# A change to a kernel

A Trainium2 kernel in raw Bass. Each change is traced through the code before it is run; then its result is given, and at the end why.

## The inputs

From the reference program:

~~~python
D_MODEL = 1024
BATCH = 1
SEQ = 1024
DEPTH = 1
DEC_BATCH = 8
DEC_SEQ = 4
PAST_LEN = 4096
PAGE_SIZE = 128
MIX_WIDTH = D_MODEL
NSA_WIDTH = MIX_WIDTH // 2
POOL_WIDTH = MIX_WIDTH - NSA_WIDTH
HEAD_DIM = 64
N_HEADS = NSA_WIDTH // HEAD_DIM
N_KV_HEADS = 2
GROUP = N_HEADS // N_KV_HEADS
ROPE_DIM = HEAD_DIM // 4
ROPE_THETA = 500000.0
CMP_BLOCK = 32
CMP_STRIDE = 16
CMP_HIDDEN = 256
SLC_BLOCK = 64
TOPK_BLOCKS = 16
WINDOW = 512
Q_BLOCK = 128
POOL_WINDOWS = (2, 4, 8, 16)
POOL_GROUP_WIDTH = POOL_WIDTH // len(POOL_WINDOWS)
POOL_STATE = max(POOL_WINDOWS) - 1
D_FF = 2816
RMS_EPS = 1e-6
FORCE_SCORE = 1e4
NEG_INF = -1e30
ATTN_SCALE = HEAD_DIM ** -0.5
KV_WIDTH = 2 * N_KV_HEADS * HEAD_DIM
OFF_KV_CMP = NSA_WIDTH
OFF_KV_SLC = OFF_KV_CMP + KV_WIDTH
OFF_KV_WIN = OFF_KV_SLC + KV_WIDTH
OFF_GATE = OFF_KV_WIN + KV_WIDTH
OFF_POOL = OFF_GATE + 3 * N_HEADS
IN_WIDTH = OFF_POOL + POOL_WIDTH
kernel_name = 'nsa_pool_macaron_hybrid_step'
~~~

The reference program's inputs, by name, type and shape:

~~~text
x_prompt: float32 [1, 1024, 1024]
x_sample: float32 [8, 4, 1024]
cache_kv_cmp: float32 [1, 320, 128, 2, 2, 64]
cache_kv_slc: float32 [1, 320, 128, 2, 2, 64]
page_table: int32 [8, 32]
state_kv_win: float32 [1, 8, 512, 2, 2, 64]
state_pool: float32 [1, 8, 15, 512]
n_ffn1: float32 [1, 1024]
w_ffn1_gate: float32 [1, 1024, 2816]
w_ffn1_up: float32 [1, 1024, 2816]
w_ffn1_down: float32 [1, 2816, 1024]
n_mix: float32 [1, 1024]
w_in: float32 [1, 1024, 1816]
w_cmp_k1: float32 [1, 2048, 256]
w_cmp_k2: float32 [1, 256, 64]
pe_cmp_k: float32 [1, 32, 64]
w_cmp_v1: float32 [1, 2048, 256]
w_cmp_v2: float32 [1, 256, 64]
pe_cmp_v: float32 [1, 32, 64]
w_pool: float32 [1, 4, 128, 128]
pool_scale: float32 [1, 512]
w_out: float32 [1, 1024, 1024]
n_ffn2: float32 [1, 1024]
w_ffn2_gate: float32 [1, 1024, 2816]
w_ffn2_up: float32 [1, 1024, 2816]
w_ffn2_down: float32 [1, 2816, 1024]
n_final: float32 [1024]
~~~

## The kernel

This version passes the check below. Parts that the changes do not touch are left out, as marked.

~~~python
from contextlib import ExitStack
import numpy as np
import concourse.bass as bass
from concourse import mybir
F32 = mybir.dt.float32
F32R = mybir.dt.float32r
I32 = mybir.dt.int32
ACT = mybir.ActivationFunctionType
ALU = mybir.AluOpType
AX = mybir.AxisListType
P = 128
BANK = 512
D_MODEL, SEQ, DEC_BATCH, DEC_SEQ = 1024, 1024, 8, 4
LOWS_AHEAD = 3
PAST_LEN, PAGE, WINDOW = 4096, 128, 512
N_SAMPLE = DEC_BATCH * DEC_SEQ
T = SEQ + N_SAMPLE
CHUNKS = 3
CH = T // CHUNKS
KT = D_MODEL // P
TT = SEQ // P + 1
D_FF = 2816
FT = D_FF // P
HD, N_HEADS, N_KV, GROUP = 64, 8, 2, 4
NSA_WIDTH, POOL_WIDTH, KV_WIDTH = 512, 512, 256
OFF_CMP, OFF_SLC, OFF_WIN, OFF_GATE = 512, 768, 1024, 1280
OFF_POOL = OFF_GATE + 3 * N_HEADS
IN_WIDTH = OFF_POOL + POOL_WIDTH
CMP_STRIDE, CMP_HIDDEN, CMP_BLOCK = 16, 256, 32
SLC_BLOCK = 64
POOL_WINDOWS = (2, 4, 8, 16)
POOL_STATE = 15
SCALE = HD ** -0.5
EPS = 1e-6
NEG = -1e30
class Order:
    def __init__(self, sem):
        self.sem, self.n = sem, 0
    def did(self, instruction):
        instruction.then_inc(self.sem, 1)
        self.n += 1
        return instruction
    def wait(self, engine):
        engine.wait_ge(self.sem, self.n)
class Mem:
    def __init__(self, nc):
        self.nc, self.serial, self.stage_sems, self.ended_sems = nc, 0, [], []
    def sem(self, name):
        self.stage_sems.append(self.lasting_sem(name))
        return self.stage_sems[-1]
# ... lines 51 to 62 left out
    def sb(self, stack, name, shape, dt=F32, side=None):
        self.serial += 1
        return stack.enter_context(self.nc.sbuf_tensor(f"{name}_{self.serial}", shape, dt, side=side))
    def ps(self, stack, name, shape=(P, BANK)):
        self.serial += 1
        return stack.enter_context(self.nc.psum_tensor(f"{name}_{self.serial}", list(shape), F32))
def product3(pe, out, w_hi, w_lo, x_hi, x_lo, first, last, onto=False):
# ... lines 70 to 75 left out
    def __init__(self, mem, scope, late_scope, K, name, side=None, lasting=False, folded=(), bare=False):
        self.K, self.folded = K, folded
        self.gain = mem.sb(scope, name + "_gain", [P, KT], side=side)
        self.inv = None if bare else mem.sb(scope, name + "_inv", [P, T], side=side)
        self.var = None if bare else mem.sb(late_scope, name + "_var", [P, CH], side=side)[:]
        self.tmp = self.sq = None
        sem = mem.lasting_sem if lasting else mem.sem
        self.gain_in = sem(name + "_gain_in")
        self.sq_done = sem(name + "_sq_done")
        self.sum_done = sem(name + "_sum_done")
        self.var_done = sem(name + "_var_done")
        self.root_done = sem(name + "_root_done")
        self.hi_done = sem(name + "_hi_done")
        self.lo_done = sem(name + "_lo_done")
        self.fold_step, self.fold_done = sem(name + "_fold_step"), sem(name + "_fold_done")
        self.step = Order(sem(name + "_dve_step"))
# ... lines 92 to 95 left out
    def square(self, act, xT, c):
        for k in range(0, KT, KT // 2):
            if c:
                act.wait_ge(self.sum_done, 2 * c if c - 1 in self.folded else 2 * c - 1 + (k > 0))
            act.activation(self.sq[:, k:k + KT // 2], xT[:, k:k + KT // 2, chunk(c)],
                           ACT.Square).then_inc(self.sq_done, 1)
# ... lines 102 to 106 left out
    def root(self, act, c):
        act.wait_ge(self.var_done, c + 1)
        act.activation(self.inv[:, chunk(c)], self.var_of(c), ACT.Sqrt).then_inc(self.root_done, 1)
    def folds(self, c):
        return len([n for n in self.folded if n <= c])
    def fold(self, dve, c):
        dve.wait_ge(self.sq_done, 2 * c + 2)
        dve.tensor_tensor(self.sq[:, 0:KT // 2], self.sq[:, 0:KT // 2], self.sq[:, KT // 2:KT],
                          ALU.add).then_inc(self.fold_step, 1)
        dve.wait_ge(self.fold_step, self.folds(c))
        dve.tensor_tensor(self.sq[:, 0:KT // 4], self.sq[:, 0:KT // 4], self.sq[:, KT // 4:KT // 2],
                          ALU.add).then_inc(self.fold_done, 1)
    def total(self, pe, bank, c):
        if c:
            pe.wait_ge(self.var_done, c)
        if c in self.folded:
            pe.wait_ge(self.fold_done, self.folds(c))
            for k in range(KT // 4):
                pe.matmul(bank[:, 0:CH], self.K["ones"][:], self.sq[:, k, :], start=(k == 0),
                          stop=(k == KT // 4 - 1)).then_inc(self.sum_done, 1)
            return
        for k in range(KT):
            if k % (KT // 2) == 0:
                pe.wait_ge(self.sq_done, 2 * c + (k > 0) + 1)
            mm = pe.matmul(bank[:, 0:CH], self.K["ones"][:], self.sq[:, k, :], start=(k == 0), stop=(k == KT - 1))
            if k % (KT // 2) == KT // 2 - 1:
                mm.then_inc(self.sum_done, 1)
    def low(self, dve, xT, h_hi, h_lo, c, ks=range(KT)):
# ... lines 135 to 139 left out
    def mean_square(self, dve, bank, c):
        dve.wait_ge(self.sum_done, 2 * c + 2)
        self.step.wait(dve)
        dve.tensor_scalar(self.var_of(c), bank[:, 0:CH], 1.0 / D_MODEL, EPS, ALU.mult, ALU.add).then_inc(self.var_done, 1)
    def invert(self, dve, c):
        step, inv = self.step, self.inv[:, chunk(c)]
        dve.wait_ge(self.var_done, c + 1)
        dve.wait_ge(self.root_done, c + 1)
        step.did(dve.reciprocal(inv, inv))
        step.wait(dve)
        step.did(dve.tensor_tensor(self.tmp[:], inv, inv, ALU.mult))
        step.wait(dve)
        step.did(dve.scalar_tensor_tensor(self.tmp[:], self.tmp[:], -0.5, self.var_of(c), ALU.mult, ALU.mult))
        step.wait(dve)
        step.did(dve.scalar_tensor_tensor(inv, self.tmp[:], 1.5, inv, ALU.add, ALU.mult))
        step.wait(dve)
class FinishRows:
    def __init__(self, mem, scope, K, xT, gain_row, y_prompt, y_sample):
        self.K, self.xT, self.gain_row, self.targets = K, xT, gain_row, (y_prompt, y_sample)
        self.gain = mem.sb(scope, "fin_gain", [P, D_MODEL])
        self.junk = mem.sb(scope, "fin_junk", [P, D_MODEL])
        self.sums, self.var, self.inv, self.tmp = [mem.sb(scope, "fin_" + name, [P, TT])
                                                   for name in ("sums", "var", "inv", "tmp")]
        self.gain_in, self.turned = mem.sem("fin_gain_in"), mem.sem("fin_turned")
        self.summed, self.var_done, self.root_done = (mem.sem("fin_summed"), mem.sem("fin_var_done"),
                                                      mem.sem("fin_root_done"))
        self.inv_ready, self.scaled = mem.sem("fin_inv_ready"), mem.sem("fin_scaled")
        self.left_done, self.right_done = mem.sem("fin_left_done"), mem.sem("fin_right_done")
        self.out_sem = [mem.sem(f"fin_out{i}") for i in range(TT)]
        self.step = Order(mem.sem("fin_dve_step"))
    def use(self, pairs_of_banks, rows):
        self.banks, self.y = pairs_of_banks, rows
    def rows_of(self, t):
        return P if t < TT - 1 else N_SAMPLE
# ... lines 174 to 187 left out
        for sem in self.out_sem:
# ... lines 189 to 198 left out
    def square(self, act, t):
        n = self.rows_of(t)
        act.wait_ge(self.turned, t + 1)
        if t:
            act.wait_ge(self.summed, t)
        act.activation(self.junk[0:n, :], self.banks[t][0:n, :], ACT.Square, scale=D_MODEL ** -0.5,
                       accum_out=self.sums[0:n, t:t + 1]).then_inc(self.summed, 1)
    def root(self, act, t):
        n = self.rows_of(t)
        act.wait_ge(self.var_done, t + 1)
        act.activation(self.inv[0:n, t:t + 1], self.var[0:n, t:t + 1], ACT.Sqrt).then_inc(self.root_done, 1)
    def scale_right(self, act, t):
        n, y = self.rows_of(t), self.y[t]
        act.wait_ge(self.inv_ready, t + 1)
        act.activation(y[0:n, BANK:D_MODEL], self.banks[t][0:n, BANK:D_MODEL], ACT.Copy,
                       scale=self.inv[0:n, t:t + 1]).then_inc(self.scaled, 1)
    def gain_right(self, pool, t):
        n, y = self.rows_of(t), self.y[t]
        pool.wait_ge(self.scaled, self.rights(t) + 1)
        pool.tensor_tensor(y[0:n, BANK:D_MODEL], y[0:n, BANK:D_MODEL], self.gain[0:n, BANK:D_MODEL],
                           ALU.mult).then_inc(self.right_done, 1)
    def mean_square(self, dve, t):
        n = self.rows_of(t)
        dve.wait_ge(self.summed, t + 1)
        dve.tensor_scalar(self.var[0:n, t:t + 1], self.sums[0:n, t:t + 1], EPS, None, ALU.add).then_inc(self.var_done, 1)
    def invert_and_left(self, dve, t):
        n, y, step = self.rows_of(t), self.y[t], self.step
        var, inv, tmp = [x[0:n, t:t + 1] for x in (self.var, self.inv, self.tmp)]
        dve.wait_ge(self.var_done, t + 1)
        dve.wait_ge(self.root_done, t + 1)
        step.did(dve.reciprocal(inv, inv))
        step.wait(dve)
        step.did(dve.scalar_tensor_tensor(tmp, inv, inv, var, ALU.mult, ALU.mult))
        step.wait(dve)
        step.did(dve.tensor_scalar(tmp, tmp, -0.5, 1.5, ALU.mult, ALU.add))
        step.wait(dve)
        dve.tensor_tensor(inv, inv, tmp, ALU.mult).then_inc(self.inv_ready, 1)
        dve.wait_ge(self.inv_ready, t + 1)
# ... lines 237 to 242 stand in the diff
    KH = KT // 2
    EVENTS = 11
# ... lines 245 to 251 left out
    DOWNS = KT * CHUNKS
# ... lines 253 to 255 left out
    wd_v = w_down.rearrange("(f p) n -> p f n", p=P)
    def order_of(q):
# ... lines 258 to 265 stand in the diff
        inv = norm.inv
        if finish:
            with ExitStack() as fin_scope:
                gain_row, y_prompt, y_sample, others_stored = finish
                fin = FinishRows(mem, fin_scope, K, xT, gain_row, y_prompt, y_sample)
# ... lines 271 to 277 stand in the diff
            last_sum = mem.sb(landing, name + "_last_sum", [P, KH, CH])
        last_lo = mem.sb(scope, name + "_last_lo", [P, KH, CH], F32R)
        last_hi = mem.sb(scope, name + "_last_hi", [P, KH, CH], F32R)
        with ExitStack() as after:
            next_sq = mem.sb(after, name + "_next_sq", [P, KT, CH])
        s_hi = mem.sb(scope, name + "_s_hi", [P, KT, CH], F32R)
        s_lo = mem.sb(scope, name + "_s_lo", [P, KT, CH], F32R)
        wd_hi = mem.sb(scope, name + "_wd_hi", [P, 2, D_MODEL], F32R)
        w_sum = mem.sb(scope, name + "_w_sum", [P, 2, KH, P])
        if not prepared:
            gu_raw = mem.sb(scope, name + "_gu_raw", [P, 2, KT, P])
        spare_temp = None
        if ahead:
            flat_w = next_w[:].rearrange("p k n -> p (k n)")
            wd_raw = flat_w[:, 0:2 * D_MODEL].rearrange("p (s n) -> p s n", s=2)
            spare_temp = flat_w[:, 2 * D_MODEL:2 * D_MODEL + CH]
            wd_lo = wd_lo[:, 0:2 * D_MODEL].rearrange("p (s n) -> p s n", s=2)
        else:
            with ExitStack() as landing:
                wd_raw = mem.sb(landing, name + "_wd_raw", [P, 2, D_MODEL])[:]
            wd_lo = mem.sb(scope, name + "_wd_lo", [P, 2, D_MODEL], F32R)[:]
        base, fifth, far, near = [mem.sb(scope, f"{name}_{part}", [P, CH])[:] for part in ("base", "fifth", "far", "near")]
# ... lines 300 to 312 stand in the diff
                                          mem.sem(name + "_w_lo_done"))
        scaled, b_made, b_hi_done, b_lo_done = (mem.sem(name + "_scaled"), mem.sem(name + "_b_made"),
# ... lines 315 to 324 left out
        gate_scaled = [mem.sem(f"{name}_gate_scaled{c}") for c in range(CHUNKS)]
        silu_done = [mem.sem(f"{name}_silu_done{c}") for c in range(CHUNKS)]
        silu_scaled = [mem.sem(f"{name}_silu_scaled{c}") for c in range(CHUNKS)]
        act_done = [mem.sem(f"{name}_act_done{c}") for c in range(CHUNKS)]
        a_hi_done = [mem.sem(f"{name}_a_hi_done{c}") for c in range(CHUNKS)]
        a_ready = [mem.sem(f"{name}_a_ready{c}") for c in range(CHUNKS)]
# ... lines 331 to 363 left out
        with nc.Block() as block:
# ... lines 365 to 376 left out
            def _(sp):
# ... lines 378 to 407 left out
                if ahead:
# ... lines 409 to 411 left out
                    sp.dma_start(next_load[0], next_load[1]).then_inc(next_landed, 16)
                    sp.wait_ge(next_norm.gain_in, 16)
            @block.scalar
            def _(act):
                def high_w(v, i):
# ... lines 417 to 423 left out
                    act.activation(w_hi[:, n % 4], form(i), ACT.Copy).then_inc(w_hi_done, 1)
                def scale(i, c, k0):
                    whole = operand(i)[0]
                    act.wait_ge(norm.gain_in, 16)
                    for k in range(KH):
                        last = act.activation(whole[:, k], xT[:, k0 + k, chunk(c)], ACT.Copy,
                                              scale=norm.gain[:, k0 + k:k0 + k + 1])
                    last.then_inc(scaled, 1)
                def high_b(i, count):
                    act.wait_ge(b_made, count)
                    whole, high, _ = operand(i)
                    act.activation(high, whole, ACT.Copy).then_inc(b_hi_done, 1)
                def high_s(k0):
                    for k in range(k0, k0 + KH):
                        act.activation(s_hi[:, k], xT[:, k, chunk(2)], ACT.Copy,
                                       scale=norm.gain[:, k:k + 1]).then_inc(s_hi_done, 1)
                def silu(g, c):
                    act.wait_ge(gate_scaled[c], g + 1)
                    act.activation(gate_of[c], gate_of[c], ACT.Silu).then_inc(silu_done[c], 1)
                def high_a(g, c):
                    act.wait_ge(act_done[c], g + 1)
                    if g >= 2:
# ... lines 446 to 477 stand in the diff
                silu(0, 2)
# ... lines 479 to 481 left out
                if not prepared:
                    scale(1, 0, 0)
                scale(2, 1, KH)
                high_b(1, 1)
                silu(1, 1)
                silu(1, 0)
# ... lines 488 to 490 left out
                act.activation(wd_hi[:], wd_raw, ACT.Copy).then_inc(wd_hi_done, 1)
# ... lines 492 to 500 left out
                for g in range(2, FT):
                    act.wait_ge(product_done, event(g, 1))
                    act.wait_ge(act_done[0], g)
                    act.activation(base, bank_1, ACT.Copy).then_inc(first_copied, 1)
# ... lines 505 to 507 left out
                    act.activation(fifth, bank_5, ACT.Copy).then_inc(fifth_copied, 1)
# ... lines 509 to 557 left out
            def _(dve):
# ... lines 559 to 577 left out
                def made_from(out, other, c, k0):
                    for k in range(KH):
                        made = dve.scalar_tensor_tensor(operand(out)[0][:, k], xT[:, k0 + k, chunk(c)],
# ... lines 581 to 583 left out
                def low_b(i):
                    whole, high, low = operand(i)
                    dve.wait_ge(b_hi_done, HIGH_ORDER.index(i) + 1)
                    dve.wait_ge(b_made, READ_BY[i])
                    dve.tensor_tensor(low, whole, high.bitcast(F32), ALU.subtract).then_inc(b_lo_done, 1)
                def low_s(k0):
                    for k in range(k0, k0 + KH):
                        dve.wait_ge(s_hi_done, k + 1)
                        dve.scalar_tensor_tensor(s_lo[:, k], xT[:, k, chunk(2)], norm.gain[:, k:k + 1],
                                                 s_hi[:, k].bitcast(F32), ALU.mult, ALU.subtract).then_inc(s_lo_done, 1)
                def rescale(g, c):
                    dve.wait_ge(silu_done[c], g + 1)
                    dve.tensor_tensor(gate_of[c], gate_of[c], inv[:, chunk(c)], ALU.mult).then_inc(silu_scaled[c], 1)
                def activate(g, c, up, ready, count):
                    dve.wait_ge(silu_scaled[c], g + 1)
                    dve.wait_ge(ready, count)
                    dve.tensor_tensor(gate_of[c], gate_of[c], up, ALU.mult).then_inc(act_done[c], 1)
# ... lines 601 to 604 left out
                def update(q, n):
                    c, m = order_of(q)[n // KT], n % KT
                    dve.wait_ge(down_done, DOWNS * q + n + 1)
                    dve.scalar_tensor_tensor(xT[:, m, chunk(c)], down_bank[n % 4], 0.5, xT[:, m, chunk(c)],
                                             ALU.mult, ALU.add).then_inc(down_free, 1)
                    return c, m
                def plain_gate(g, c, bank, count):
# ... lines 612 to 614 left out
                    dve.tensor_tensor(gate_of[c], bank, inv[:, chunk(c)], ALU.mult).then_inc(gate_scaled[c], 1)
                def down_low(q):
                    dve.wait_ge(wd_hi_done, q + 1)
                    dve.tensor_tensor(wd_lo, wd_raw, wd_hi[:].bitcast(F32), ALU.subtract).then_inc(wd_split, 1)
# ... lines 619 to 657 stand in the diff
                    low_w(1, 0)
                    low_w(1, 4)
                    rescale(0, 2)
# ... lines 661 to 664 left out
                def second_tile():
                    if not prepared:
# ... lines 667 to 799 left out
            def _(pe):
# ... lines 801 to 822 left out
                def first_tile():
                    for c in range(CHUNKS):
                        for j, bank in enumerate(((bank_1, bank_5, bank_gate)[c], (bank_6, bank_7, bank_up)[c])):
                            for k in range(KT):
                                slot, part = 2 * j + k // KH, k % KH
                                if c == 0 and part == 0:
# ... lines 829 to 833 left out
                                high, low = ((s_hi[:, k, :], s_lo[:, k, :]) if c == 2 else
                                             (h_hi[:, k, chunk(c)], h_lo[:, k, chunk(c)]))
# ... lines 836 to 843 stand in the diff
                        pe.wait_ge(w_lo_done, 4 + slot + 1)
                        for c in (1, 0, 2):
# ... lines 846 to 848 left out
                            for part in range(KH):
                                k = KH * half + part
                                high, low = ((s_hi[:, k, :], s_lo[:, k, :]) if c == 2 else
                                             (h_hi[:, k, chunk(c)], h_lo[:, k, chunk(c)]))
                                mm = product3(pe, bank, w_hi[:, slot, part, :], w_lo[:, slot, part, :], high, low,
# ... lines 854 to 856 left out
                def tile(g):
                    q, first = g // 2, g % 2 == 0
# ... lines 859 to 892 left out
                def turn(c, m):
# ... lines 894 to 898 left out
                        pe.wait_ge(act_done[2], FT)
                    pe.wait_ge(down_free, DOWNS * (PAIRS - 1) + KT * -(-(t + 1) * P // CH))
# ... lines 901 to 909 stand in the diff
                        tile(2 * q + 1)
                    else:
                        first_tile()
                        second_tile()
                    pe.wait_ge(wd_split, q + 1)
                    if q == 0:
                        pe.wait_ge(norm.var_done, CHUNKS)
                    for n in range(DOWNS):
                        c, m = order_of(q)[n // KT], n % KT
                        if m == 0:
                            pe.wait_ge(a_ready[c], 2 * q + 2)
                        if n >= 4:
# ... lines 922 to 946 left out
def stage_compress_prompt(nc, mem, K, packed, w1_first, w1_second, w2, bias, kc_out, vc_out, constants, narrow,
# ... lines 948 to 951 left out
    NF = CMP_HIDDEN // P
    UNITS = KT // 2
    with ExitStack() as scope:
# ... lines 955 to 962 left out
        rows = [mem.sb(scope, f"cp_rows{j}", [P, CMP_HIDDEN]) for j in range(2)]
        hidden = [mem.sb(scope, f"cp_hidden{j}", [P, NF, N_KV, N]) for j in range(2)]
        banks = [mem.ps(scope, f"cp_turn{i}") for i in range(UNITS)]
# ... lines 966 to 969 left out
        constants_landed, zeroed = mem.sem("cp_constants_landed"), mem.sem("cp_zeroed")
# ... lines 971 to 977 left out
        with nc.Block() as block:
# ... lines 979 to 990 left out
            def _(act):
                def high_w1(j, q):
                    part = (slice(None), slice(None), slice(2 * q, 2 * q + 2))
# ... lines 994 to 1016 left out
            def _(dve):
                def low_w1(j, q):
                    dve.wait_ge(w_hi_done, UNITS * j + q + 1)
                    part = (slice(None), slice(None), slice(2 * q, 2 * q + 2))
# ... lines 1021 to 1042 left out
            def _(pe):
# ... lines 1044 to 1092 left out
                pe.wait_ge(zeroed, 1)
                hidden_of(0, after_first)
                hidden_of(1, after_second)
# ... lines 1096 to 1102 stand in the diff
    SLOTS = CMP_BLOCK // CMP_STRIDE
    NF = CMP_HIDDEN // P
    UNITS = 2 * KT
    RING, AHEAD, XRING = 3, 2, 4
# ... lines 1107 to 1133 left out
    with ExitStack() as scope:
        raw = trunk[:].rearrange("p k t -> p (k t)")[:, 0:2 * ROW].rearrange("p (h n) -> p h n", h=2)
        with ExitStack() as x_scope:
            x_in = [mem.sb(x_scope, f"cs_x_in{i}", [P, D_MODEL]) for i in range(XRING)]
# ... lines 1138 to 1141 left out
        rows_of = mem.sb(scope, "cs_rows_of", [P, 2, NS], I32)
        packed = [mem.sb(scope, f"cs_packed{i}", [P, N_KV, CMP_STRIDE, HD]) for i in range(4)]
        w1_hi = [mem.sb(scope, f"cs_w1_hi{j}", [P, 3, KT, CMP_HIDDEN], F32R) for j in range(2)]
        with ExitStack() as landing:
            whole = [mem.sb(landing, f"cs_w1_whole{j}", [P, 3, KT, CMP_HIDDEN]) for j in range(2)]
# ... lines 1147 to 1149 left out
        x = [mem.sb(scope, f"cs_x{i}", [P, 3, WIDTH + 2]) for i in range(RING)]
        x_hi = [mem.sb(scope, f"cs_x_hi{i}", [P, 3, WIDTH + 2], F32R) for i in range(RING)]
# ... lines 1152 to 1157 stand in the diff
        sum_bank = [[mem.ps(scope, f"cs_sum{f}{m}") for m in range(3)] for f in range(NF)]
        constants_landed = mem.sem("cs_constants_landed")
# ... lines 1160 to 1164 left out
        x_landed = [mem.sem(f"cs_x_landed{i}") for i in range(XRING)]
        w_summed, w_hi_done, w_split = mem.sem("cs_w_summed"), mem.sem("cs_w_hi_done"), mem.sem("cs_w_split")
# ... lines 1167 to 1173 stand in the diff
        shared_done = mem.sem("cs_shared_done")
        added, gelu_done = mem.sem("cs_added"), mem.sem("cs_gelu_done")
# ... lines 1176 to 1181 left out
        with nc.Block() as block:
            @block.sync
            def _(sp):
                def load_x(t):
                    if t < XRING:
# ... lines 1187 to 1192 stand in the diff
                        sp.dma_start(x_in[t % XRING][0:N_SAMPLE, :], x_sample).then_inc(x_landed[t % XRING], 16)
                def save(b):
# ... lines 1195 to 1198 left out
                sp.dma_start(spread_sb[:], spread).then_inc(index_landed, 16)
# ... lines 1200 to 1221 left out
            def _(pool):
                def sum_w1(j, k0, k1):
                    pool.tensor_tensor(whole[j][:, ODD, k0:k1], whole[j][:, 0, k0:k1], whole[j][:, 1, k0:k1],
                                       ALU.add).then_inc(w_summed, 1)
# ... lines 1226 to 1251 left out
            def _(act):
                def high_w1(j, k0, k1):
                    for m in range(3):
                        last = act.activation(w1_hi[j][:, m, k0:k1], whole[j][:, m, k0:k1], ACT.Copy)
                    last.then_inc(w_hi_done, 1)
                def pack(b, j, h):
# ... lines 1258 to 1261 left out
                    act.activation(packed[2 * j + h][:], rows[:, j], ACT.Copy).then_inc(packed_done, 1)
# ... lines 1263 to 1267 left out
                def take_odd(n):
# ... lines 1269 to 1272 left out
                    act.activation(chunks_of(x[s], ODD), both(turn_bank[i % 2])[:, 1], ACT.Copy).then_inc(odd_done, 1)
                def high_x(n):
# ... lines 1275 to 1278 left out
                    act.activation(x_hi[s][:], x[s][:], ACT.Copy).then_inc(x_hi_done, 1)
                def take_shared(b, j):
                    for f in range(NF):
# ... lines 1282 to 1284 left out
                        act.activation(shared[:, f], sum_bank[f][ODD][:, 0:WIDTH].rearrange("p (g n) -> p g n", g=N_KV),
                                       ACT.Copy).then_inc(shared_done, 1)
                def take_x_half(t):
                    i = place[("x", t, 1)]
                    rows = P if t < TT - 1 else N_SAMPLE
                    act.wait_ge(turned, i + 1)
# ... lines 1291 to 1296 stand in the diff
                        if b == 0:
                            act.wait_ge(bias_done, NF * j + f + 1)
# ... lines 1299 to 1301 left out
                for m in (0, 1):
                    act.activation(w1_hi[0][:, m], whole[0][:, m], ACT.Copy)
# ... lines 1304 to 1306 left out
                act.activation(w1_hi[0][:, ODD], whole[0][:, ODD], ACT.Copy).then_inc(w_hi_done, 1)
                for n in range(TOTAL + SECOND_AFTER + 1):
                    b, u = divmod(n, UNITS)
                    if n < TOTAL:
                        take_odd(n)
                        high_x(n)
# ... lines 1313 to 1318 stand in the diff
                        gelu(*ended(n, GELU_AFTER))
                    if b == 0 and u in (2, 3, 4, 5):
# ... lines 1321 to 1323 left out
                        pack(b, 1, u % 5)
                    if b < NS - 1 and u in (UNITS - 3, UNITS - 2):
# ... lines 1326 to 1331 stand in the diff
                z.then_inc(zeroed, 1)
                def low_w1(j, k0, k1):
                    for m in range(3):
                        last = dve.tensor_tensor(w1_lo[j][:, m, k0:k1], whole[j][:, m, k0:k1],
                                                 w1_hi[j][:, m, k0:k1].bitcast(F32), ALU.subtract)
                    last.then_inc(w_split, 1)
                def take_chunks(n):
# ... lines 1339 to 1344 left out
                    if n < UNITS:
                        if n == 0:
                            dve.wait_ge(zeroed, 1)
# ... lines 1348 to 1365 left out
                def add(b, j):
# ... lines 1367 to 1392 left out
                for h in range(2):
                    last = dve.tensor_scalar(rows_of[:, h], sum_bank[0][0][:, 0:NS], chunk_sb[:, h:h + 1], None, ALU.add)
# ... lines 1395 to 1506 left out
def stage_project(nc, mem, K, trunk, gain, w_in, z, z_sample, uT, outs, constants, state_pool, w_pool,
# ... lines 1508 to 1512 left out
    for first in range(0, OFF_POOL, QUARTER):
# ... lines 1514 to 1524 left out
    UNITS = [(i, m, c) for i in range(2) for m in range(2) for c in range(CHUNKS)]
# ... lines 1526 to 1533 left out
    NS = DEC_BATCH * POOL_STATE
    maps_behind = {(2, 5): 0, (2, 8): 1, (3, 2): 2, (3, 6): 3}
    with ExitStack() as scope:
        norm.sq, norm.tmp = z[:, 0:KT, OFF_CMP:OFF_CMP + CH], z[:, 1, 864:864 + CH]
# ... lines 1538 to 1544 left out
        scale = mem.sb(scope, "pl_scale", [P, 4])
# ... lines 1546 to 1549 left out
        banks = [mem.ps(scope, f"in_bank{i}") for i in range(4)]
        sum_bank, row_bank = mem.ps(scope, "in_sum_bank"), mem.ps(scope, "pl_row_bank")
# ... lines 1552 to 1555 left out
        w_used, ahead, cmp_stored = mem.sem("in_w_used"), mem.sem("in_ahead"), mem.sem("in_cmp_stored")
# ... lines 1557 to 1569 left out
        def rows_of(t):
            return P if t < TT - 1 else N_SAMPLE
# ... lines 1572 to 1868 left out
def stage_attend_prompt(nc, mem, K, z, kcp, vcp, mixT, saved_rows, loads_ahead, ahead, rows_out, copied,
# ... lines 1870 to 1875 left out
    CMP, SLC, WIN = 0, 1, 2
# ... lines 1877 to 1879 left out
    RING = 2
# ... lines 1881 to 1928 left out
        sums = mem.sb(scope, "at_sums", [P, 2, GROUP, 3])
        factor = mem.sb(scope, "at_factor", [P, 2, 3, GROUP])
        factor_rows = mem.sb(scope, "at_factor_rows", [ROWS, P])
        spread = mem.sb(scope, "at_spread", [P, 3, GROUP, P])
# ... lines 1933 to 1953 left out
        def rows_of(x):
            return value_units(x[1])[x[2]][2]
# ... lines 1956 to 2292 left out
def stage_attend_sample(nc, mem, K, z_s, pages, cache_slc, state_win, kc, vc, gate, win_mask, ahead,
                        ahead_count, mixT, w_out, w_out_raw, w_out_landed, state_ahead, state_ahead_landed, vc_landed,
                        mask_landed):
    NP = PAST_LEN // PAGE
    HB = 2
    RQ = DEC_BATCH // HB
# ... lines 2299 to 2302 left out
    GP = BANK // P
    KG = NP // GP
    RING = 4
# ... lines 2306 to 2318 left out
    UNITS = [2 if kind == "w" else 1 for kind, _, _ in STEPS]
# ... lines 2320 to 2349 left out
        total = mem.sb(scope, "as_total", [P, HB])
# ... lines 2351 to 2647 left out
                def rows_of(b):
                    return slice(ROWS * b, ROWS * (b + 1))
# ... lines 2650 to 2680 left out
                        tr = pe.transpose(kt_bank[b % 2][:, j * P:(j + 1) * P], tiles[j], K["ident"][:])
# ... lines 2682 to 2764 left out
def stage_out_project(nc, mem, K, trunk, x_saved, w_out, w_raw_all, w_landed, mix_hi, mix_lo, norm, gain,
# ... lines 2766 to 2768 left out
    AHEAD = len(w_landed)
# ... lines 2770 to 2775 left out
        norm.sq = spare[:, 0:KT * CH].rearrange("p (k n) -> p k n", k=KT)
        norm.tmp = spare[:, KT * CH:(KT + 1) * CH]
        banks = [mem.ps(scope, f"op_bank{i}") for i in range(4)]
        sum_bank = mem.ps(scope, "op_sum_bank")
        x_in = [mem.sem(f"op_x_in{c}") for c in range(CHUNKS)]
# ... lines 2781 to 2908 left out
def trunk_step(nc, x_prompt, x_sample, cache_cmp, cache_slc, page_table, state_win, state_pool,
# ... lines 2910 to 2918 left out
    gates_saved = nc.dram_tensor("gates_saved", [N_SAMPLE, 3 * N_HEADS], F32).ap()
# ... lines 2920 to 2925 left out
    with ExitStack() as whole:
        mem = Mem(nc)
        K = {"ident": mem.sb(whole, "ident", [P, P]), "ones": mem.sb(whole, "ones", [P, P])}
# ... lines 2929 to 2939 stand in the diff
                         state_win[0, b].rearrange("t c g d -> t (c g d)")[DEC_SEQ:WINDOW, :]) for b in range(DEC_BATCH)]
        state_copies.append((new_pool_sample[0, :, 0:POOL_STATE - DEC_SEQ, :], state_pool[0, :, DEC_SEQ:POOL_STATE, :]))
        states_copied = mem.lasting_sem("states_copied")
        projection = whole.enter_context(ExitStack())
        h_hi = mem.sb(projection, "in_h_hi", [P, KT, T], F32R, side="right")
        with ExitStack() as landing:
            f1_b_sum = mem.sb(landing, "f1_b_sum", [P, KT, T], side="right")
        h_lo = mem.sb(projection, "in_h_lo", [P, KT, T], F32R, side="right")
        in_norm = LateNorm(mem, projection, projection, K, "in", "right", True, (0,))
        with ExitStack() as landing:
            f1_wd_lo = mem.sb(landing, "f1_wd_lo", [P, KT * OFF_POOL // 4], F32R, side="right")
        in_w_raw = mem.sb(projection, "in_w_raw", [P, KT, OFF_POOL // 4], side="right")
        in_first_landed = mem.lasting_sem("in_first_landed")
# ... lines 2953 to 2959 stand in the diff
            z_sample = mem.sb(mixer, "z_sample", [P, OFF_POOL])
            with ExitStack() as scope_z:
# ... lines 2962 to 2964 left out
                for name, width in (("ident16", P), ("diagonal", P), ("edge", P), ("blocks", 120)):
                    K[name] = mem.sb(scope_z, name, [P, width], BF16)
                K["has_block"] = mem.sb(scope_z, "has_block", [P, 1])
                with ExitStack() as scope:
# ... lines 2969 to 2974 left out
                    with ExitStack() as inner:
                        for name, shape in (("cos", [P, TT, 8]), ("sin", [P, TT, 8]), ("inv_count", [P, 4, 16])):
                            K[name] = mem.sb(inner, name, shape)
                        constants = [(K["cos"][:], c_cos), (K["sin"][:], c_sin), (K["inv_count"][:], c_inv_count)]
# ... lines 2979 to 3043 left out
        stage_ffn(nc, mem, K, trunk, n_ffn2, w2_gate[0], w2_up[0], w2_down[0], "f2", f2_b_sum,
                  prepared=(f2_h_hi, f2_h_lo, f2_norm, f2_gu_raw, f2_landed),
# ... lines 3046 to 3059 left out
    inv = np.power(f32(500000.0), -np.arange(8, dtype=f32) / f32(8)).astype(f32)
# ... lines 3061 to 3067 left out
    row, col = np.arange(P)[:, None], np.arange(P)[None]
# ... lines 3069 to 3075 left out
        ident=np.eye(P, dtype=f32), ones=np.ones((P, P), f32), cos=tiles(np.cos(ang)), sin=tiles(np.sin(ang)),
# ... lines 3077 to 3082 left out
        spread=np.where(row[0:32] == col // 4, PAGE // CMP_STRIDE, 0).astype(f32),
# ... lines 3084 to 3103 left out
        args.append(nc.dram_tensor(name, a.shape, mybir.dt.from_np(a.dtype), kind="ExternalInput").ap())
    for i, shape in enumerate(_OUTS):
# ... lines 3106 to 3109 left out
~~~

## The check

Each version is built for the chip and then run in the instruction-level simulator with its race detector on. The run must end, and the outputs must be finite and agree with the reference within bounds. A version can fail by a data race, a semaphore race, a deadlock, NaN or inf, wrong values, a read of memory that it has not written, or a refusal by the build. The simulator fills memory that was never written with NaN and refuses most reads of bytes that still belong to an earlier tile.

## Change 1, to the kernel above

~~~diff
--- before.py
+++ after.py
@@ -237,6 +237,52 @@
         width = BANK if self.shared(t) else D_MODEL
         dve.scalar_tensor_tensor(y[0:n, 0:width], self.banks[t][0:n, 0:width], inv, self.gain[0:n, 0:width],
                                  ALU.mult, ALU.mult).then_inc(self.left_done, 1)
+class TokenNorm:
+    def __init__(self, mem, scope, early_scope, name, K, sums, inv):
+        self.K, self.sums, self.inv = K, sums, inv
+        self.col, self.tmp = [mem.sb(early_scope, f"{name}_token_{part}", [P, TT]) for part in ("inv", "tmp")]
+        self.diagonal = mem.sb(early_scope, name + "_token_diagonal", [P, TT, P])
+        self.var_done, self.root_done, self.ready, self.made, self.spread_done, self.taken = [
+            mem.sem(f"{name}_token_{what}") for what in ("var_done", "root_done", "ready", "made", "spread_done", "taken")]
+        self.step = Order(mem.sem(name + "_token_step"))
+        self.banks = ()
+    def mean_square(self, dve):
+        dve.tensor_scalar(self.sums[:], self.sums[:], EPS, None, ALU.add).then_inc(self.var_done, 1)
+    def root(self, act):
+        act.wait_ge(self.var_done, 1)
+        act.activation(self.col[:], self.sums[:], ACT.Sqrt).then_inc(self.root_done, 1)
+    def invert(self, dve):
+        step, col, tmp = self.step, self.col[:], self.tmp[:]
+        dve.wait_ge(self.root_done, 1)
+        step.did(dve.reciprocal(col, col))
+        step.wait(dve)
+        step.did(dve.tensor_tensor(tmp, col, col, ALU.mult))
+        step.wait(dve)
+        step.did(dve.scalar_tensor_tensor(tmp, tmp, -0.5, self.sums[:], ALU.mult, ALU.mult))
+        step.wait(dve)
+        dve.scalar_tensor_tensor(col, tmp, 1.5, col, ALU.add, ALU.mult).then_inc(self.ready, 1)
+    def rows_of(self, t):
+        return P if t < TT - 1 else N_SAMPLE
+    def diagonals(self, act):
+        act.wait_ge(self.ready, 1)
+        for t in range(TT):
+            n = self.rows_of(t)
+            act.activation(self.diagonal[:, t, 0:n], self.K["ident"][:, 0:n], ACT.Copy,
+                           scale=self.col[:, t:t + 1]).then_inc(self.made, 1)
+    def spread(self, pe):
+        for t in range(TT - 1):
+            pe.wait_ge(self.made, t + 1)
+            pe.matmul(self.banks[t // 4][:, t % 4 * P:t % 4 * P + P], self.K["ones"][:], self.diagonal[:, t, :],
+                      start=True, stop=True).then_inc(self.spread_done, 1)
+    def spread_last(self, pe):
+        pe.wait_ge(self.made, TT)
+        pe.wait_ge(self.taken, 1)
+        pe.matmul(self.banks[2][:, 0:N_SAMPLE], self.K["ones"][:], self.diagonal[:, TT - 1, 0:N_SAMPLE],
+                  start=True, stop=True).then_inc(self.spread_done, 1)
+    def take(self, act, i):
+        first, last = 4 * P * i, min(4 * P * (i + 1), T)
+        act.wait_ge(self.spread_done, min(4 * (i + 1), TT))
+        act.activation(self.inv[:, first:last], self.banks[i][:, 0:last - first], ACT.Copy).then_inc(self.taken, 1)
 def stage_ffn(nc, mem, K, xT, gain, w_gate, w_up, w_down, name, b_sum, copies=(), copied=None,
               ahead=None, finish=None, prepared=None):
     PAIRS = FT // 2
@@ -258,8 +304,8 @@
         return (1, 0, 2) if q < PAIRS - 1 else (0, 1, 2)
     with ExitStack() as scope:
         if ahead:
-            h_hi, h_lo, next_norm, next_gain, next_w, wd_lo, next_load, next_landed = ahead
-            norm = LateNorm(mem, scope, scope, K, name, folded=(2,), bare=True)
+            h_hi, h_lo, next_norm, next_gain, next_w, wd_lo, next_load, next_landed, token_sums = ahead
+            norm = LateNorm(mem, scope, scope, K, name, bare=True)
             norm.inv, norm.var = next_norm.inv, next_norm.var
         else:
             h_hi, h_lo, norm, gu_raw, first_landed = prepared
@@ -271,7 +317,10 @@
         w_hi = mem.sb(scope, name + "_w_hi", [P, 4, KH, P], F32R)
         w_lo = mem.sb(scope, name + "_w_lo", [P, 4, KH, P], F32R)
         with ExitStack() as norm_scope:
-            norm.sq = mem.sb(norm_scope, name + "_sq", [P, KT, CH])[:]
+            if prepared:
+                norm.sq = mem.sb(norm_scope, name + "_sq", [P, KT, CH])[:]
+            else:
+                token_norm = TokenNorm(mem, scope, norm_scope, name, K, token_sums, norm.inv)
         a_hi = mem.sb(scope, name + "_a_hi", [P, 2, T], F32R)
         a_lo = mem.sb(scope, name + "_a_lo", [P, 2, T], F32R)
         with ExitStack() as landing:
@@ -300,13 +349,13 @@
         above = spare_temp if ahead else mem.sb(scope, name + "_above", [P, CH])[:]
         third = norm.var[:]
         norm.tmp = above
-        if not prepared:
-            norm.var = (base, fifth, third)
         doubles = [mem.ps(scope, f"{name}_bank{i}", (P, 2 * BANK)) for i in range(4)]
         singles = [x[:, i * BANK:(i + 1) * BANK] for x in doubles for i in range(2)]
         bank_1, bank_6, bank_5, bank_7, bank_gate, bank_up = [x[:, 0:CH] for x in singles[2:8]]
         down_bank = [x[:, 0:CH] for x in singles[0:4]]
         sum_bank = singles[0]
+        if ahead:
+            token_norm.banks = (singles[0], singles[1], singles[0])
         raw_landed = first_landed if prepared else [[mem.sem(f"{name}_{matrix}_landed{h}") for h in range(2)]
                                                     for matrix in ("gate", "up")]
         w_summed, w_hi_done, w_lo_done = (mem.sem(name + "_w_summed"), mem.sem(name + "_w_hi_done"),
@@ -446,32 +495,29 @@
                         act.wait_ge(down_done, DOWNS * (g // 2))
                     act.activation(a_hi[:, g % 2, chunk(c)], gate_of[c], ACT.Copy).then_inc(a_hi_done[c], 1)
                 if not prepared:
-                    norm.square(act, xT, 0)
                     norm.high(act, xT, h_hi, 0)
-                    norm.square(act, xT, 1)
                 for i in PLAIN_FORMS:
                     high_w(0, i)
                 if not prepared:
-                    norm.root(act, 0)
+                    token_norm.root(act)
                     norm.high(act, xT, h_hi, 1)
-                    norm.square(act, xT, 2)
+                    token_norm.diagonals(act)
                 high_s(0)
                 high_s(KH)
                 if prepared:
                     norm.square(act, xT, 2)
                     scale(1, 0, 0)
                 else:
-                    norm.root(act, 1)
+                    token_norm.take(act, 0)
+                    token_norm.take(act, 1)
+                    token_norm.take(act, 2)
                 silu(0, 0)
                 if prepared:
                     act.wait_ge(norm.sum_done, 2 * CHUNKS)
                 high_a(0, 0)
+                silu(0, 1)
                 if prepared:
-                    silu(0, 1)
                     norm.root(act, 2)
-                else:
-                    norm.root(act, 2)
-                    silu(0, 1)
                 high_a(0, 1)
                 high_w(1, 0)
                 high_w(1, 4)
@@ -619,39 +665,32 @@
                 def first_tile():
                     dve.wait_ge(norm.gain_in, 16)
                     if not prepared:
+                        token_norm.mean_square(dve)
                         norm.low(dve, xT, h_hi, h_lo, 0)
-                        norm.mean_square(dve, sum_bank, 0)
                     for i in PLAIN_FORMS:
                         low_w(0, i)
                     if not prepared:
+                        token_norm.invert(dve)
                         norm.low(dve, xT, h_hi, h_lo, 1)
-                        norm.mean_square(dve, sum_bank, 1)
-                        norm.fold(dve, 2)
                     low_s(0)
                     low_s(KH)
                     if prepared:
                         norm.fold(dve, 2)
                     else:
-                        norm.invert(dve, 0)
+                        dve.wait_ge(token_norm.taken, 3)
                     plain_gate(0, 0, bank_1, 1)
                     if prepared:
                         dve.wait_ge(scaled, 1)
                         made_from(1, 1, 1, 0)
-                    else:
-                        norm.mean_square(dve, sum_bank, 2)
-                        norm.invert(dve, 1)
                     rescale(0, 0)
                     activate(0, 0, bank_6, product_done, event(0, 2))
                     if prepared:
                         norm.mean_square(dve, sum_bank, 2)
                     plain_gate(0, 1, bank_5, 3)
                     low_a(0, 0)
+                    rescale(0, 1)
                     if prepared:
-                        rescale(0, 1)
                         norm.invert(dve, 2)
-                    else:
-                        norm.invert(dve, 2)
-                        rescale(0, 1)
                     activate(0, 1, bank_7, product_done, event(0, 4))
                     plain_gate(0, 2, bank_gate, 5)
                     low_a(0, 1)
@@ -836,8 +875,12 @@
                                 mm = product3(pe, bank, w_hi[:, slot, part, :], w_lo[:, slot, part, :], high, low,
                                               k == 0, k == KT - 1)
                             mm.then_inc(product_done, 1)
-                            if (c, j) == ((1, 0) if prepared else (0, 1)):
+                            if prepared and (c, j) == (1, 0):
                                 norm.total(pe, sum_bank, 2)
+                            if not prepared and (c, j) == (0, 0):
+                                token_norm.spread(pe)
+                            if not prepared and (c, j) == (0, 1):
+                                token_norm.spread_last(pe)
                 def second_tile():
                     for slot in range(4):
                         j, half = slot // 2, slot % 2
@@ -901,9 +944,6 @@
                     if t >= 2:
                         fin.wait_taken(pe, t - 2)
                     fin.turn(pe, t)
-                if not prepared:
-                    norm.total(pe, sum_bank, 0)
-                    norm.total(pe, sum_bank, 1)
                 for q in range(PAIRS):
                     if q:
                         tile(2 * q)
@@ -1096,7 +1136,7 @@
                 flip(1)
                 second(1)
 def stage_compress_sample(nc, mem, K, page_rows, spread, chunk_of, source, w1, w2, pe_cols, bias, kc_saved, vc_saved,
-                          constants, trunk, x_prompt, x_sample, pages, page_limit):
+                          constants, trunk, x_prompt, x_sample, pages, page_limit, token_sums):
     NS, N_CHUNKS = DEC_BATCH, PAST_LEN // CMP_STRIDE
     PAIRS = N_CHUNKS // 2
     WIDTH = N_KV * PAIRS
@@ -1152,6 +1192,7 @@
         x_lo = [mem.sb(scope, f"cs_x_lo{i}", [P, 3, WIDTH + 2], F32R) for i in range(RING)]
         shared = mem.sb(scope, "cs_shared", [P, NF, N_KV, PAIRS])
         hidden = mem.sb(scope, "cs_hidden", [P, NF, N_KV, N_CHUNKS])
+        squares = mem.sb(scope, "cs_squares", [P, D_MODEL])
         kc_out = [mem.sb(scope, f"cs_kc{i}", [P, N_CHUNKS]) for i in range(2)]
         vc_out = [mem.sb(scope, f"cs_vc{i}", [P, 2 * P]) for i in range(2)]
         turn_bank = [mem.ps(scope, f"cs_turn{i}") for i in range(2)]
@@ -1167,7 +1208,7 @@
         bias_step, bias_done = mem.sem("cs_bias_step"), mem.sem("cs_bias_done")
         zeroed = mem.sem("cs_zeroed")
         packed_done, turned, turn_taken = mem.sem("cs_packed_done"), mem.sem("cs_turned"), mem.sem("cs_turn_taken")
-        x_half_taken = mem.sem("cs_x_half_taken")
+        x_half_taken, x_squared = mem.sem("cs_x_half_taken"), mem.sem("cs_x_squared")
         odd_done, x_hi_done = mem.sem("cs_odd_done"), mem.sem("cs_x_hi_done")
         diff_lo_done, odd_lo_done = mem.sem("cs_diff_lo_done"), mem.sem("cs_odd_lo_done")
         mm_done, sum_done = mem.sem("cs_mm_done"), mem.sem("cs_sum_done")
@@ -1187,6 +1228,7 @@
                         sp.wait_ge(turned, place[("c", LAST + KT - 1)] + 1)
                     else:
                         sp.wait_ge(turned, place[("x", t - XRING, 1)] + 1)
+                        sp.wait_ge(x_squared, t - XRING + 1)
                     if t < TT - 1:
                         sp.dma_start(x_in[t % XRING][:], x_prompt[t * P:(t + 1) * P, :]).then_inc(x_landed[t % XRING], 16)
                     else:
@@ -1291,6 +1333,14 @@
                     act.activation(trunk[:, 4:8, t * P:t * P + rows],
                                    turn_bank[i % 2][:].rearrange("p (k n) -> p k n", k=4)[:, :, 0:rows],
                                    ACT.Copy).then_inc(x_half_taken, 1)
+                def square_x(t):
+                    rows = P if t < TT - 1 else N_SAMPLE
+                    act.wait_ge(x_landed[t % XRING], 16 * (t // XRING + 1))
+                    act.wait_ge(zeroed, 1)
+                    if t:
+                        act.wait_ge(x_squared, t)
+                    act.activation(squares[0:rows], x_in[t % XRING][0:rows], ACT.Square, scale=D_MODEL ** -0.5,
+                                   accum_out=token_sums[0:rows, t:t + 1]).then_inc(x_squared, 1)
                 def gelu(b, j):
                     for f in range(NF):
                         act.wait_ge(added, 2 * (NF * (2 * b + j) + f + 1))
@@ -1313,6 +1363,7 @@
                     for _, t, half in x_behind[n]:
                         if half == 1:
                             take_x_half(t)
+                            square_x(t)
                     if ended(n, AHEAD):
                         take_shared(*ended(n, AHEAD))
                     if ended(n, GELU_AFTER):
@@ -1326,6 +1377,7 @@
                         pack(b + 1, 0, u - UNITS + 3)
             @block.vector
             def _(dve):
+                dve.memset(token_sums[:], 1.0)
                 for s in range(RING):
                     dve.memset(x[s][:, :, WIDTH:WIDTH + 2], 0.0)
                     z = dve.memset(chunks_of(x[s], DIFF_ODD)[:, :, PAIRS - 1:PAIRS], 0.0)
@@ -2929,11 +2981,12 @@
         pages = mem.sb(whole, "pages", [1, DEC_BATCH * n_pages], I32)
         cmp_bias = mem.sb(whole, "cmp_bias", [P, 2 * CMP_HIDDEN // P])
         trunk = mem.sb(whole, "trunk", [P, KT, T])
+        token_sums = mem.sb(whole, "token_sums", [P, TT])
         stage_compress_sample(nc, mem, K, page_columns, c_spread, c_chunk_of,
                               cache_cmp[0].rearrange("a (c s) k g d -> (a c) (s k g d)", s=CMP_STRIDE), *cmp_weights, cmp_bias, kc_saved, vc_saved,
                               [(K["ident"][:], c_ident), (K["ones"][:], c_ones), (pages[:], page_table)],
                               trunk, x_prompt[0], x_sample.rearrange("b t n -> (b t) n"), pages,
-                              cache_slc.shape[1] - 1)
+                              cache_slc.shape[1] - 1, token_sums)
         mem.end_stage()
         win_rows = WINDOW - DEC_SEQ
         state_copies = [(new_win_sample[0, b].rearrange("t c g d -> t (c g d)")[0:win_rows, :],
@@ -2953,7 +3006,7 @@
         first_w = (in_w_raw[:, :, 0:POOL_WIDTH // 2],
                    w_in[0].rearrange("(k p) n -> p k n", p=P)[:, :, OFF_POOL:OFF_POOL + POOL_WIDTH // 2])
         stage_ffn(nc, mem, K, trunk, n_ffn1, w1_gate[0], w1_up[0], w1_down[0], "f1", f1_b_sum,
-                  state_copies, states_copied, (h_hi, h_lo, in_norm, n_mix, in_w_raw, f1_wd_lo, first_w, in_first_landed))
+                  state_copies, states_copied, (h_hi, h_lo, in_norm, n_mix, in_w_raw, f1_wd_lo, first_w, in_first_landed, token_sums))
         mem.end_stage()
         ahead, rows_copied = mem.lasting_sem("loaded_ahead"), mem.lasting_sem("rows_copied")
         with ExitStack() as mixer, ExitStack() as late:
~~~

### Trace

**Step 1. The hunks in order.**
- New class `TokenNorm`: tiles `col` and `tmp` [128, 9] and `diagonal` [128, 9, 128]; six semaphores and an `Order`; PSUM through `banks`.
- `stage_ffn` head: `ahead` gains `token_sums`, and the f1 `LateNorm` loses `folded`.
- `norm.sq` is made only when `prepared`; otherwise a `TokenNorm` goes in `norm_scope`.
- The `norm.var = (base, fifth, third)` assignment goes, and `token_norm.banks = (singles[0], singles[1], singles[0])` arrives.
- ScalarE: `norm.square` and `norm.root` leave the f1 path; `root`, `diagonals` and three `take` calls enter.
- VectorE: f1 loses `norm.mean_square` 0, 1, 2, `norm.fold` and `norm.invert`. It gains token `mean_square`, token `invert`, and a wait on `taken` for 3.
- TensorE: the f1 calls of `norm.total` go; `spread` follows (0, 0) and `spread_last` follows (0, 1).
- `stage_compress_sample`: `squares` [128, 1024], semaphore `x_squared`, a wait in `load_x`, `square_x`, and a memset of `token_sums` to 1.0.
- `trunk_step`: allocates `token_sums` [128, 9] and passes it to both stages.

**Step 2. Are the sums complete and initialised?** `dve.memset(token_sums[:], 1.0)` precedes the memset that raises `zeroed` on the same strict-FIFO queue, and `square_x` has `act.wait_ge(zeroed, 1)`. Tile t=0 waits `x_landed[0]` for 16; t=4 waits `x_landed[0]` for 32; t=8 waits for 48 and writes rows 0 to 31 of column 8. Rows 32 to 127 of that column keep 1.0. The scale `D_MODEL ** -0.5` squares to 1/1024, so each column holds a mean square. Every byte that `mean_square` reads has a writer.

**Step 3. Can the ring of `x_in` be overrun or stall?** `load_x(4)` waits `x_squared` for 1, and `load_x(8)` waits for 5, so slot 0 is not refilled under the ScalarE read. `square_x(t)` follows `take_x_half(t)`, which waits for the same turn that `load_x(t + 4)` already waited for. The printed lines show no load that this square needs behind that wait. The rewriting of `squares` is ordered by `act.wait_ge(x_squared, t)`.

**Step 4. Space for `squares`, 4096 bytes per partition.** The formable terms are:
- ident and ones 1024, pages 1024 (32 pages per sequence), bias 16, trunk 33792, sums 36, `rows_of` 64;
- packed 32768, `w1_hi` 49152, a low copy of equal size 49152;
- nine x tiles of 3096, 27864;
- shared 2048, hidden 4096, squares 4096, kc and vc 4096.

Together they make 209228. The Trainium skill's SBUF page puts usable space near 208 KiB, so about 3,600 bytes stay for spread, chunk, w2 and position tiles. Those allocations are left out, so the total cannot be settled; nothing printed shows an overflow.

**Step 5. The token inverse in f1.** VectorE adds EPS and raises token `var_done` to 1. ScalarE `root` waits for 1 and writes all of `col`. `invert` waits `root_done` for 1 and forms r(1.5 - 0.5 r²v), with a wait between each dependent pair; the last op raises `ready`. `diagonals` waits for `ready` and scales the columns of ident. For t=8 only columns 0 to 31 are written, and only those are read. A matmul of ones against a diagonal gives the inverse of token j in every partition, which is the layout that `inv` needs. The operands are SBUF sources with a PSUM output of at most 128 columns.

**Step 6. Banks and counts of the spread.** `spread` writes t=0..3 to `singles[0]` and t=4..7 to `singles[1]`, taking `spread_done` to 8. `take(0)` waits for 4 and `take(1)` for 8. Could `take(0)` read `singles[0]` while PE writes it? After the fourth matmul, PE moves to `singles[1]` and returns to `singles[0]` only in `spread_last`, after `pe.wait_ge(self.taken, 1)`. `take(2)` waits for 9 and copies columns 1024 to 1055. The three takes raise `taken` to 3, which VectorE waits for before `plain_gate(0, 0, ...)`. No cycle shows here.

**Step 7. Overlay of `norm_scope`.** Its 4680 bytes are handed to `a_hi` (8448 bytes). The first write, `high_a(0, 0)`, follows `take(2)` on ScalarE, which has waited for all nine matmuls. VectorE's last use of `tmp` comes before `ready`, which ScalarE also waited for. The reuse is ordered.

**Step 8. Who still waits on what was removed?** The removed f1 work was the only printed source of increments on `norm.sq_done`, `sum_done`, `var_done` and `root_done`. Waits on them stand inside the removed or `prepared` methods, with `act.wait_ge(norm.sum_done, 2 * CHUNKS)` under `if prepared`. One remains in TensorE's main loop, outside every diff hunk:

`if q == 0:` / `pe.wait_ge(norm.var_done, CHUNKS)`

It has no `prepared` guard. Does anything raise this semaphore to 3 in f1? `norm` there is `LateNorm(mem, scope, scope, K, name, bare=True)`, whose constructor makes its own `self.var_done = sem(name + "_var_done")`. The only printed increment is in `LateNorm.mean_square`. Before the change it was called for c = 0, 1 and 2, giving exactly 3.

**Step 9. Following that wait.** All three calls are deleted from the f1 path; the surviving `norm.mean_square(dve, sum_bank, 2)` is under `if prepared`. `token_norm.mean_square` raises `token_norm.var_done`, another object's semaphore, and only to 1. The line `norm.inv, norm.var = next_norm.inv, next_norm.var` shares tiles, not semaphores. Work for `next_norm` would raise `next_norm.var_done`, a different semaphore. In f1 `norm.var_done` therefore stays at 0.

At q = 0 PE runs `first_tile`, `second_tile` and the `wd_split` wait, then stops at 0 >= 3. No down matmul issues, so `down_done` stays at 0; VectorE's `update` waits on `down_done`, and ScalarE's `high_a` for g >= 2 waits on it too. The Block never ends.

**Step 10. Weighing.** The stall is met on every schedule, in the first pair of the first feed-forward stage. The data path of the new norm looks right and does not fail earlier. The only rival is a build refusal for space in the compress stage, which the left-out allocations keep open but nothing printed supports. The forecast is a hang of TensorE on `norm.var_done`, with the other engines waiting behind it.

Verdict before the run: it deadlocks (chance of passing: 4 in 100).

### Result

The version deadlocked.

~~~text
DeadlockException: Deadlock detected!
simulate(): machine quiescent with 14 timeline(s) still parked — deadlock:
  Core 0: PE is stuck at I-10139 (EventSemaphore, just before kernel.py:70): f1_var_done_115 (Sem154) is 0 and must be >= 3. Nothing found on this core adds to it under that name.
  Core 0: SP is stuck at I-6370 (DMACopy, kernel.py:440): f1_down_done_195 (Sem210) is 0 and must be >= 24. PE I-10145 (Matmult, kernel.py:72) would add 1, but comes 6 instructions after I-10139, where PE is stuck; 263 more instr
~~~

## Trying a fix

Steps 8 and 9 found this fault: PE's `f1_var_done_115` is 0 against 3, the unguarded `CHUNKS` wait before the down matmuls; SP's `f1_down_done_195`, 0 against 24, follows. In f1 the wait must count the three takes that empty `singles[0]` and `singles[1]`. The message is cut after SP.

~~~diff
--- before.py
+++ after.py
@@ -954,5 +954,8 @@
                     pe.wait_ge(wd_split, q + 1)
                     if q == 0:
-                        pe.wait_ge(norm.var_done, CHUNKS)
+                        if prepared:
+                            pe.wait_ge(norm.var_done, CHUNKS)
+                        else:
+                            pe.wait_ge(token_norm.taken, len(token_norm.banks))
                     for n in range(DOWNS):
                         c, m = order_of(q)[n // KT], n % KT
~~~

The three `take` calls raise `token_norm.taken` to 3, and VectorE already passes that count before `plain_gate(0, 0, bank_1, 1)`, so PE's new wait is met. It also orders the down matmuls after the reads of `singles[0]` and `singles[1]`. The prepared stage keeps its wait, and no space is added. The remaining risk is another wait, race or wrong value later in the run, in lines left out, that the hang hid. Chance of passing: 85 in 100.

The patched version passed the check.

The run confirms the repair: it ended, raced nowhere and gave values within bounds; it was not run on a chip. The patch cures the fault and gives up no part of the change. The cause's "must count the three takes" is too strong: VectorE waits for `taken` at 3 before `plain_gate(0, 0, bank_1, 1)`, so `a_ready` likely orders the down matmuls already, though its increment is left out.

## Why change 1 failed

A wait needs enough increments from work that still runs; the code and the message give this rule. In the passing kernel `mean_square` for c = 0, 1 and 2 supplied them, and the wait kept the down matmuls off `sum_bank`, which is also `down_bank[0]`, until VectorE had read it.

A chip would hang too (not run): the Trainium skill's page on debugging hangs lists unsatisfiable semaphore waits as a cause.

The trace in hindsight. The forecast was right, by the real cause. Steps 8 and 9 decided it, and both hold. The recounted numbers hold, among them 209228 bytes in step 4, 4680 and 8448 in step 7, and `taken` reaching 3 in step 6.

Step 4 rested partly on left-out lines: 32 pages per sequence, the low copy of `w1_hi` and the remaining small tiles. The result settles that doubt, since the failing version built and ran. The patched version also settles, in the simulator, the `x_squared` ring of step 3 and the overlay of step 7.

To carry over. When a change removes or replaces increments of a semaphore on some path, search every engine's code, including lines outside the diff, for waits on that semaphore which the path still reaches. Where a wait can no longer be met, give it a source that still runs and protects the memory it guarded, or drop it where other waits already protect that memory.
